# A change to a kernel

A Trainium2 kernel in raw Bass. Each change is traced through the code before it is run; then its result is given, and at the end why.

## The inputs

From the reference program:

~~~python
D_MODEL = 1024
BATCH = 1
SEQ = 256
DEPTH = 2
CHUNK = 64
Q_BLOCK = 128
N_A_LAYERS = DEPTH // 2
N_B_LAYERS = DEPTH - N_A_LAYERS
DIFF_HEADS = 8
DIFF_HEAD_DIM = D_MODEL // (2 * DIFF_HEADS)
DIFF_V_DIM = 2 * DIFF_HEAD_DIM
SB_HEADS = 16
SB_HEAD_DIM = D_MODEL // SB_HEADS
PEER_HEADS = 8
PEER_N_KEYS = 128
PEER_N_EXPERTS = PEER_N_KEYS * PEER_N_KEYS
PEER_TOPK = 16
PEER_QUERY_DIM = 128
PEER_HALF = PEER_QUERY_DIM // 2
PEER_TOKEN_BLOCK = 128
ROPE_THETA = 10000.0
LN_EPS = 1e-5
RMS_EPS = 1e-5
DEEPNORM_ALPHA = (2.0 * DEPTH) ** 0.25
DEEPNORM_BETA = (8.0 * DEPTH) ** -0.25
N_A_LAYERS_2 = DEPTH // 2
N_B_LAYERS_2 = DEPTH - N_A_LAYERS_2
D_FF = 2816
RMS_EPS_2 = 1e-6
RWKV_HEAD = 64
RWKV_HEADS = D_MODEL // RWKV_HEAD
DECAY_LORA = 64
AAA_LORA = 64
GATE_LORA = 128
GN_EPS = 64e-5
ATT_HEAD = 64
Q_HEADS = D_MODEL // ATT_HEAD
KV_HEADS = 4
GROUP = Q_HEADS // KV_HEADS
WINDOW = 128
BLOCK = 128
KV_WIDTH = KV_HEADS * ATT_HEAD
MASK_VALUE = -1e30
def setup_inputs(seed=0):
    out = dict(first_inputs(seed))
    for name, value in second_inputs(seed + 1).items():
        if name != "x":
            out[name + "_2"] = value
    return out
def setup_inputs(seed=0):
    import zlib
    import numpy as np
    out = dict(_drawn_inputs(seed))
    spreads = {}
    factors = {'subln_g_a': 2.849, 'rwkv_w1_2': 8.0, 'rwkv_w2_2': 8.0, 'attn_b_q_2': 7.433}
    for name, (base, spread) in spreads.items():
        noise = np.random.default_rng([zlib.crc32(name.encode()), seed]).standard_normal(out[name].shape)
        drawn = base * np.exp(spread * noise) if base else spread * noise
        out[name] = __import__('jax').numpy.asarray(drawn.astype(out[name].dtype))
    for name, factor in factors.items():
        out[name] = (out[name] * factor).astype(out[name].dtype)
    return out
~~~

## The kernel

This version passes the check below. Parts that the changes do not touch are left out, as marked.

~~~python
from contextlib import ExitStack
import math
import numpy as np
import concourse.bass as bass
from concourse import mybir
from concourse.alu_op_type import AluOpType as ALU
ACT = mybir.ActivationFunctionType
AX = mybir.AxisListType.X
F32 = mybir.dt.float32
R32 = mybir.dt.float32r
U32 = mybir.dt.uint32
P = 128
SEQ, D = 256, 1024
TB = SEQ // P
KT = D // P
HALF = 512
# ... lines 17 to 19 left out
HD = 64
DIFF_HEADS, HEADS = 8, 16
LAMBDA_INIT = 0.8 - 0.6 * math.exp(-0.3 * 0)
NKEY, TOPK, PH = 128, 16, 8
D_FF = 2816
FT = D_FF // P
KV_HEADS, GROUP = 4, 4
# ... lines 27 to 83 left out
class Line:
    def __init__(self, sem, engine):
        self.sem, self.engine, self.count, self.seen = sem, engine, 0, {}
    def wait(self, *marks):
        for m in marks:
            if m is None or self.seen.get(id(m.sem), 0) >= m.value:
                continue
            self.seen[id(m.sem)] = m.value
            if self.engine:
                self.engine.wait_ge(m.sem, m.value)
    def last(self):
        return Mark(self.sem, self.count) if self.count else None
    def do(self, make, *after, chain=True):
        self.wait(*after)
        if chain:
            self.wait(self.last())
        self.count += 1
        if self.engine:
            make(self.engine).then_inc(self.sem, 1)
        return self.last()
    def run(self, makes, *after):
        self.wait(*after)
        self.count += 1
        if self.engine:
            for make in makes:
                made = make(self.engine)
            made.then_inc(self.sem, 1)
        return self.last()
    def dma(self, out, in_, sem, value, *after):
        self.wait(*after)
# ... lines 114 to 116 left out
class Ring:
    def __init__(self, slots):
        self.slots, self.free, self.n = slots, [()] * len(slots), 0
    def take(self):
        self.at = self.n % len(self.slots)
        self.n += 1
        return self.slots[self.at], self.free[self.at], self.at
    def give(self, at, *marks):
        self.free[at] = marks
def bcast(ap, axis, n):
    a = ap.unsqueeze(axis)
    shape = list(a.shape)
    shape[axis] = n
    return a.broadcast_to(shape)
class Program:
    RAW, SPLIT = 3, 3
    def __init__(self, nc, dram, out, stages, ctx, placed, which=None, engine=None):
        self.nc, self.dram, self.out, self.ctx, self.placed = nc, dram, out, ctx, placed
# ... lines 135 to 140 left out
        sb = lambda *a: self.sb(ctx, *a)
        self.resid = sb("resid", [P, TB, D], F32)
        self.xt_hi = sb("xt_hi", [P, KT, SEQ], R32)
        self.xt_lo = sb("xt_lo", [P, KT, SEQ], R32)
        self.fixed = sb("fixed", [P, 2 * P], F32)
        self.ident, self.iota = self.fixed[:, 0:P], self.fixed[:, P:2 * P]
        self.chan = sb("chan", [P, N_CH], F32)
        self.raw = [sb(f"w_raw{i}", [P, D], F32) for i in range(self.RAW)]
        self.hi = [sb(f"w_hi{i}", [P, D], R32) for i in range(self.SPLIT)]
        self.lo = [sb(f"w_lo{i}", [P, D], R32) for i in range(self.SPLIT)]
        self.raw_sem = [self.sem(f"w_raw_loaded{i}") for i in range(self.RAW)]
        self.banks = [self.place(ctx, f"bank{i}", lambda: nc.psum_tensor(f"bank{i}", [P, HALF], F32))
                      for i in range(8)]
# ... lines 154 to 157 left out
        self.bank_free = [()] * 8
# ... lines 159 to 164 left out
    def sb(self, ctx, name, shape, dt=F32):
        self.n_names += 1
        name = f"{name}_{self.n_names}"
        return self.place(ctx, name, lambda: self.nc.sbuf_tensor(name, shape, dt))
    def load(self, out, in_, *after):
        self.n_load += 1
        return self.pool.dma(out, in_, self.sem(f"load{self.n_load}"), 16, *after)
# ... lines 172 to 174 left out
    def const(self, ctx, *names):
        got, marks = {}, []
# ... lines 177 to 184 left out
    def join(self):
        lines = (self.pe, self.act, self.dve, self.pool)
        marks = [a.last() for a in lines]
        for a in lines:
            a.wait(*marks)
    def prepare(self):
        n = self.prepared
        self.prepared += 1
        raw, hi, lo = self.raw[n % self.RAW], self.hi[n % self.SPLIT], self.lo[n % self.SPLIT]
# ... lines 194 to 210 left out
    def product_cols(self, name, bank, xh, xl, *after):
        hi, lo, ready = self.piece(name)
        out = self.banks[bank][:, 0:SEQ]
        makes = []
        for k in range(KT):
            wh, wl = hi[:, k * P:(k + 1) * P], lo[:, k * P:(k + 1) * P]
            for w, x in ((wh, xh), (wh, xl), (wl, xh)):
                first, final = not makes, len(makes) == 3 * KT - 1
                makes.append(lambda e, w=w, x=x, k=k, first=first, final=final: e.matmul(
                    out, w, x[:, k, :], start=first, stop=final))
        m = self.pe.run(makes, *ready, *self.bank_free[bank], *after)
        self.used_by(m)
        return m
    def rows_step(self, name, banks, xh, xl, first, final, *after):
        hi, lo, ready = self.piece(name)
        makes = []
        for tb in range(TB):
            sh, sl = xh[:, tb * P:(tb + 1) * P], xl[:, tb * P:(tb + 1) * P]
            for s, w, st, en in ((sh, hi, first, False), (sh, lo, False, False), (sl, hi, False, final)):
                for half in range(2):
                    b = self.banks[banks[tb * 2 + half]]
                    makes.append(lambda e, b=b, s=s, w=w, half=half, st=st, en=en: e.matmul(
                        b[:, :], s, w[:, half * HALF:(half + 1) * HALF], start=st, stop=en))
        free = [m for b in banks for m in self.bank_free[b]] if first else []
        m = self.pe.run(makes, *ready, *free, *after)
        self.used_by(m)
        return m
# ... lines 238 to 241 left out
    def transpose_split(self, src, src_mark, hi, lo, scale=None, tmp=None, dst_free=(), banks=(0, 1, 2, 3)):
        marks = []
        for n in range(KT // 2):
            b = banks[n % len(banks)]
            bank = self.banks[b]
# ... lines 247 to 255 left out
            wide = bank[:, :].rearrange("p (a t) -> p a t", a=2)
# ... lines 257 to 260 left out
            else:
                for i in range(2):
                    sc = scale(2 * n + i)
# ... lines 264 to 276 left out
    def transpose_plain(self, src, src_mark, dst, *after, banks=(4, 5, 6, 7)):
        for n in range(KT // 2):
            b = banks[n % len(banks)]
            bank = self.banks[b]
# ... lines 281 to 292 left out
        return self.transpose_split(self.resid, mark, self.xt_hi, self.xt_lo, dst_free=(self.pe.last(),))
# ... lines 294 to 296 left out
    def layer_norm(self, ctx, y, y_mark, g, b, *row_marks):
        st = self.sb(ctx, f"ln_stats{self.n_load}", [P, TB, 2, 6], F32)
        mv = self.sb(ctx, f"ln_mv{self.n_load}", [P, TB, 2], F32)
        self.dve.wait(y_mark)
        for tb in range(TB):
            for h in range(2):
                m = self.dve.do(lambda e: e.bn_stats(st[:, tb, h, :], y[:, tb, h * HALF:(h + 1) * HALF]))
        for tb in range(TB):
# ... lines 305 to 308 left out
        for tb in range(TB):
            self.dve.do(lambda e: e.tensor_scalar(y[:, tb, :], y[:, tb, :], mv[:, tb, 0:1], mv[:, tb, 1:2],
                                                  ALU.subtract, ALU.mult))
        for tb in range(TB):
            self.dve.do(lambda e: e.tensor_tensor(y[:, tb, :], y[:, tb, :], g[:, :], ALU.mult), *row_marks)
        for tb in range(TB):
# ... lines 315 to 317 left out
        for tb in range(TB):
# ... lines 319 to 322 left out
    def pre_norm(self, ctx, scale, hi, lo, tmp, dst_free=()):
# ... lines 324 to 326 left out
        for tb in range(TB):
            m = self.dve.do(lambda e: e.tensor_scalar(xn[:, tb, :], self.resid[:, tb, :], ss[:, tb:tb + 1], None,
                                                      ALU.mult), m)
        return self.transpose_split(xn, m, hi, lo, scale=scale, tmp=tmp, dst_free=dst_free)
# ... lines 331 to 338 left out
        for tb in range(TB):
# ... lines 340 to 344 left out
    def close_first(self, ctx, y, tag, banks, m):
        g = self.sb(ctx, f"row_g{tag}", [P, D], F32)
        b = self.sb(ctx, f"row_b{tag}", [P, D], F32)
        gm, bm = self.row(f"ln_g{tag}", g[:, :]), self.row(f"ln_b{tag}", b[:, :])
        for tb in range(TB):
            for h in range(2):
                bk = self.banks[banks[tb * 2 + h]]
                m = self.dve.do(lambda e: e.scalar_tensor_tensor(
                    y[:, tb, h * HALF:(h + 1) * HALF], self.resid[:, tb, h * HALF:(h + 1) * HALF], ALPHA,
                    bk[:, :], ALU.mult, ALU.add), m)
                self.bank_free[banks[tb * 2 + h]] = (m,)
        m = self.layer_norm(ctx, y, m, g, b, gm, bm)
        return self.refresh_xt(m)
    def out_rows(self, banks, dst, m, add=None):
        marks = []
        for tb in range(TB):
            for h in range(2):
                bk, d = self.banks[banks[tb * 2 + h]], dst[:, tb, h * HALF:(h + 1) * HALF]
# ... lines 363 to 369 left out
    def start(self):
        x = self.dram["x"].rearrange("(b p) d -> p b d", p=P)
        marks = [self.load(self.resid[:, :, :], x), self.load(self.fixed[:, :], self.dram["fixed"]),
                 self.load(self.chan[:, :], self.dram["chan"])]
        for line in (self.pe, self.act, self.dve, self.pool):
            line.wait(*marks)
        if self.stages[0] in ("diff", "peer0", "stick", "peer1"):
            self.refresh_xt(None)
    def finish(self):
        for tb in range(TB):
            self.pool.wait(self.dve.last())
        m = self.load(self.out.rearrange("(b p) d -> p b d", p=P), self.resid[:, :, :])
        self.pool.wait(m)
    def diff(self):
        with ExitStack() as ctx:
# ... lines 385 to 390 left out
            qt, kt = sb("qt", [P, KT, SEQ]), sb("kt", [P, KT, SEQ])
# ... lines 392 to 401 left out
            marks = []
# ... lines 403 to 420 left out
            a_ring = Ring([sb(f"a{i}", [P, SEQ]) for i in range(3)])
            at_ring = Ring([sb(f"at{i}", [P, SEQ]) for i in range(3)])
            st_ring = Ring([sb(f"st{i}", [P, 8]) for i in range(3)])
            score_bank, turn_bank, out_bank = Ring([0, 1, 2, 3]), Ring([4, 5]), Ring([6, 7])
            for b in range(8):
                self.bank_free[b] = ()
            for tb in range(TB):
                n = (tb + 1) * P
                mask = c["diff_mask"][:, tb * SEQ:tb * SEQ + n]
                for h in range(DIFF_HEADS):
                    s, s_free, s_at = s_ring.take()
                    st, st_free, st_at = st_ring.take()
                    for mp in range(2):
                        bk, b_free, b_at = score_bank.take()
                        bank = self.banks[bk]
                        r = slice(mp * HD, (mp + 1) * HD)
                        pm = self.pe.run([lambda e: e.matmul(bank[:, 0:n], qt[r, h, tb * P:(tb + 1) * P],
                                                             kt[r, h, 0:n], start=True, stop=True)], *b_free)
                        d = self.dve.do(lambda e: e.scalar_tensor_tensor(
                            s[:, mp, 0:n], bank[:, 0:n], scale, mask, ALU.mult, ALU.add), pm, *s_free, *st_free,
                            chain=False)
                        score_bank.give(b_at, d)
                    d = self.dve.do(lambda e: e.tensor_reduce(st[:, 0:2], s[:, :, 0:n], AX, ALU.max, negate=True), d)
                    for mp in range(2):
                        a = self.act.do(lambda e: e.activation(s[:, mp, 0:n], s[:, mp, 0:n], ACT.Exp,
                                                               bias=st[:, mp:mp + 1], accum_out=st[:, 2 + mp:3 + mp]),
                                        d, chain=False)
                    av, a_free, a_at = a_ring.take()
                    self.dve.do(lambda e: e.reciprocal(st[:, 4:6], st[:, 2:4]), a)
# ... lines 450 to 453 left out
                    d = self.dve.do(lambda e: e.scalar_tensor_tensor(av[:, 0:n], s[:, 1, 0:n], st[:, 6:7],
                                                                     av[:, 0:n], ALU.mult, ALU.add))
                    s_ring.give(s_at, d)
                    st_ring.give(st_at, d)
                    self.values(av, d, n, tb, h, a_ring, a_at, at_ring, turn_bank, out_bank,
                                v[:, :, h * P:(h + 1) * P], o)
            self.join()
            ss = sb("ss", [P, TB * DIFF_HEADS])
            ov = o[:, :, :].rearrange("p b (h d) -> p (b h) d", d=P)
            sq = q[:, :, :].rearrange("p b (h d) -> p (b h) d", d=P)
            self.dve.do(lambda e: e.tensor_tensor(sq, ov, ov, ALU.mult))
            self.dve.do(lambda e: e.tensor_reduce(ss[:, :], sq, AX, ALU.add))
            m = self.dve.do(lambda e: e.tensor_scalar(ss[:, :], ss[:, :], 1.0 / P, RMS_EPS, ALU.mult, ALU.add))
            m = self.inv_sqrt(ss[:, :], m)
            self.dve.do(lambda e: e.tensor_scalar(ss[:, :], ss[:, :], 1.0 - LAMBDA_INIT, None, ALU.mult))
            self.dve.do(lambda e: e.tensor_tensor(ov, ov, bcast(ss[:, :], 2, P), ALU.mult))
            m = self.dve.do(lambda e: e.tensor_tensor(ov, ov, bcast(small[:, 256:384], 1, TB * DIFF_HEADS), ALU.mult))
            marks = self.transpose_split(o, m, ot_hi, ot_lo)
            m = self.product_rows("w_o_a", (4, 5, 6, 7), ot_hi, ot_lo, *marks)
            self.close_first(ctx, k, "00", (4, 5, 6, 7), m)
            self.join()
    def values(self, av, av_mark, n, tb, h, a_ring, a_at, at_ring, turn_bank, out_bank, v, o):
        at, at_free, at_at = at_ring.take()
        tk, t_free, t_at = turn_bank.take()
        tbank = self.banks[tk]
        t = self.pe.run([lambda e, i=i: e.transpose(tbank[:, i * P:(i + 1) * P], av[:, i * P:(i + 1) * P], self.ident)
                         for i in range(n // P)], av_mark, *t_free)
        a_ring.give(a_at, t)
        a = self.act.do(lambda e: e.activation(at[:, 0:n], tbank[:, 0:n], ACT.Copy), t, *at_free, chain=False)
        turn_bank.give(t_at, a)
        ok, o_free, o_at = out_bank.take()
        obank = self.banks[ok]
        w = v.shape[-1]
        m = self.pe.run([lambda e, i=i: e.matmul(obank[:, 0:w], at[:, i * P:(i + 1) * P], v[:, i, :],
                                                 start=i == 0, stop=i == n // P - 1) for i in range(n // P)],
                        a, *o_free)
# ... lines 490 to 632 stand in the diff
            self.bank_free[b] = ()
        hidden = {}
        turn = 0
        def hid(i):
            nonlocal turn
            banks = []
            for _ in range(n_up):
                b = turn % 4
                turn += 1
                m = self.product_cols(up, b, xh, xl, *(after if i == 0 else ()))
                banks.append(b)
            bk = [self.banks[b] for b in banks]
            (g, ring, at), d, freed = activate(i, bk[0] if n_up == 1 else bk, m)
            for b in banks:
                self.bank_free[b] = (freed,)
            (gh, gl), gh_free, gh_at = gh_ring.take()
            a = self.act.do(lambda e: e.activation(gh[:, :], g[:, :], ACT.Copy), d, *gh_free, chain=False)
            d = self.dve.do(lambda e: e.tensor_tensor(gl[:, :], g[:, :], gh[:, :].bitcast(F32), ALU.subtract), a,
                            *gh_free, chain=False)
            ring.give(at, d)
            hidden[i] = (gh, gl, gh_at, a, d)
        hid(0)
        for i in range(tiles):
            if i + 1 < tiles:
                hid(i + 1)
            gh, gl, gh_at, a, d = hidden.pop(i)
            m = self.rows_step(down, (4, 5, 6, 7), gh[:, :], gl[:, :], i == 0, i == tiles - 1, a, d)
            gh_ring.give(gh_at, m)
        return m
    def stick(self):
        with ExitStack() as ctx:
            sb = lambda name, shape, dt=F32: self.sb(ctx, "sk_" + name, shape, dt)
            c, cm = self.const(ctx, "sb_keep", "sb_drop")
            self.dve.wait(*cm)
            kt, qt = sb("kt", [P, KT, SEQ]), sb("qt", [P, KT, SEQ])
            v, y, o = sb("v", [P, TB, D]), sb("y", [P, TB, D]), sb("o", [P, TB, D])
            ot_hi, ot_lo = sb("ot_hi", [P, KT, SEQ], R32), sb("ot_lo", [P, KT, SEQ], R32)
            last = (self.act.last(), self.dve.last())
            for j in range(KT):
                b = j % 4
                m = self.product_cols("kv_k", b, self.xt_hi, self.xt_lo, *last)
                a = self.act.do(lambda e: e.activation(kt[:, j, :], self.banks[b][:, 0:SEQ], ACT.Copy), m, chain=False)
                self.bank_free[b] = (a,)
            m = self.product_rows("kv_v", (4, 5, 6, 7), self.xt_hi, self.xt_lo)
            self.out_rows((4, 5, 6, 7), v, m)
            for j in range(KT):
                b = j % 4
                m = self.product_cols("sb_q", b, self.xt_hi, self.xt_lo)
                a = self.act.do(lambda e: e.activation(qt[:, j, :], self.banks[b][:, 0:SEQ], ACT.Copy), m, chain=False)
                self.bank_free[b] = (a,)
            self.join()
            scale = HD ** -0.5
            l_ring = Ring([sb(f"l{i}", [P, SEQ]) for i in range(3)])
            c_ring = Ring([sb(f"c{i}", [P, SEQ]) for i in range(3)])
            a_ring = Ring([sb(f"a{i}", [P, SEQ]) for i in range(3)])
            at_ring = Ring([sb(f"at{i}", [P, SEQ]) for i in range(3)])
            ones = sb("ones", [P, SEQ])
            self.dve.do(lambda e: e.memset(ones[:, :], 1.0))
            score_bank, turn_bank, out_bank = Ring([0, 1, 2, 3]), Ring([4, 5]), Ring([6, 7])
            for tb in range(TB):
                n = (tb + 1) * P
                keep, drop = (c[x][:, tb * SEQ:tb * SEQ + n] for x in ("sb_keep", "sb_drop"))
                for h in range(HEADS):
                    r = slice((h % 2) * HD, (h % 2 + 1) * HD)
                    bk, b_free, b_at = score_bank.take()
                    z = self.banks[bk]
                    pm = self.pe.run([lambda e: e.matmul(z[:, 0:n], qt[r, h // 2, tb * P:(tb + 1) * P],
                                                         kt[r, h // 2, 0:n], start=True, stop=True)], *b_free)
                    l, l_free, l_at = l_ring.take()
# ... lines 702 to 722 left out
            marks = self.transpose_split(o, self.act.last(), ot_hi, ot_lo)
# ... lines 724 to 726 left out
    def ffn(self, layer, which):
        tag = f"{layer}{which}"
        with ExitStack() as ctx:
            tmp = self.sb(ctx, f"ff_tmp{tag}", [P, KT, SEQ], F32)
            marks = self.pre_norm(ctx, lambda j: self.ch("pre", (layer * 3 + 2 * which) * 8 + j), self.xt_hi,
                                  self.xt_lo, tmp, (self.pe.last(),))
            g_ring = Ring([self.sb(ctx, f"ff_g{tag}{i}", [P, SEQ], F32) for i in range(2)])
            gh_ring = Ring([(self.sb(ctx, f"ff_hi{tag}{i}", [P, SEQ], R32),
                             self.sb(ctx, f"ff_lo{tag}{i}", [P, SEQ], R32)) for i in range(2)])
            def activate(i, banks, m):
                g, g_free, g_at = g_ring.take()
                a = self.act.do(lambda e: e.activation(g[:, :], banks[0][:, 0:SEQ], ACT.Silu), m, *g_free,
                                chain=False)
                d = self.dve.do(lambda e: e.tensor_tensor(g[:, :], banks[1][:, 0:SEQ], g[:, :], ALU.mult), a, m,
                                chain=False)
                return (g, g_ring, g_at), d, d
# ... lines 743 to 747 left out
    def swa_kv(self):
        ctx = self.ctx
        self.k_sh = self.sb(ctx, "k_shared", [P, KV_HEADS, SEQ], F32)
        self.v_sh = self.sb(ctx, "v_shared", [P, TB, 256], F32)
        with ExitStack() as ctx:
# ... lines 753 to 756 left out
            marks = self.pre_norm(ctx, lambda j: self.ch("kv_g", j), self.xt_hi, self.xt_lo, tmp, (self.pe.last(),))
# ... lines 758 to 762 left out
            for p in range(2):
                hi, lo, ready = self.piece("kv2_v")
# ... lines 765 to 782 left out
    def swa(self):
        with ExitStack() as ctx:
# ... lines 785 to 790 left out
            tmp, qt = sb("tmp", [P, KT, SEQ]), sb("qt", [P, KT, SEQ])
            o, y = sb("o", [P, TB, D]), sb("y", [P, TB, D])
            ot_hi, ot_lo = sb("ot_hi", [P, KT, SEQ], R32), sb("ot_lo", [P, KT, SEQ], R32)
            marks = self.pre_norm(ctx, lambda j: self.ch("pre", 4 * 8 + j), self.xt_hi, self.xt_lo, tmp,
# ... lines 795 to 801 left out
            self.dve.wait(*cm)
# ... lines 803 to 808 left out
            score_bank, turn_bank, out_bank = Ring([0, 1, 2, 3]), Ring([4, 5]), Ring([6, 7])
            for tb in range(TB):
                n = (tb + 1) * P
                mask = c["swa_mask"][:, tb * SEQ:tb * SEQ + n]
                for h in range(HEADS):
                    r = slice((h % 2) * HD, (h % 2 + 1) * HD)
                    g = h // GROUP
                    bk, b_free, b_at = score_bank.take()
                    bank = self.banks[bk]
# ... lines 818 to 841 left out
            marks = self.transpose_split(o, self.act.last(), ot_hi, ot_lo)
# ... lines 843 to 851 left out
    def mix_split(self, i, u, xx, xm, *after):
        m = self.mix(i, u, xx, xm, *after)
        free = self.pe.last()
# ... lines 855 to 857 left out
    def rwkv(self):
        dve, act, pe = self.dve, self.act, self.pe
        with ExitStack() as ctx:
# ... lines 861 to 872 left out
            with ExitStack() as c3:
# ... lines 874 to 886 left out
                dve.wait(*rm)
# ... lines 888 to 894 left out
                marks = self.transpose_split(y, m, self.xt_hi, self.xt_lo, dst_free=(pe.last(),))
# ... lines 896 to 899 left out
    def rwkv_inputs(self, ctx, ar, bt, kt, v, g, bonus, carry):
        dve, act, pe = self.dve, self.act, self.pe
        sb = lambda name, shape, dt=F32: self.sb(ctx, "ri_" + name, shape, dt)
        c, cm = self.const(ctx, "pair_ones", "head_ones")
        lora = {}
        for name, shape in (("w1", [P, KT, 64]), ("a1", [P, KT, 64]), ("g1", [P, KT, P]), ("w2", [64, D]),
                            ("a2", [64, D]), ("g2", [P, D])):
# ... lines 907 to 920 left out
        with ExitStack() as c0:
            xm = [self.sb(c0, f"ri_xm{i}", [P, KT, SEQ]) for i in range(2)]
            pe.wait(*cm)
# ... lines 924 to 1027 left out
    def rwkv_chunks(self, ctx, ar, bt, kt, v, y, carry):
        dve, act, pe = self.dve, self.act, self.pe
        sb = lambda name, shape, dt=F32: self.sb(ctx, "rc_" + name, shape, dt)
        c, cm = self.const(ctx, "gram_mask", "levels")
        dve.wait(*cm)
# ... lines 1033 to 1040 left out
        for tb in range(TB):
            ts = slice(tb * P, (tb + 1) * P)
            grams = []
            for h in range(HEADS):
                r, j, b = slice((h % 2) * HD, (h % 2 + 1) * HD), h // 2, h % 8
                bank = self.banks[b]
# ... lines 1047 to 1058 left out
            ident = bcast(self.ident, 1, 4)
            for level in range(LEVELS):
                lm = bcast(c["levels"][:, level * P:(level + 1) * P], 1, 4)
                for q in range(G4):
                    hs = slice(4 * q, 4 * q + 4)
                    prev = state_marks[q]
                    wide = lambda bank: bank[:, :].rearrange("p (h t) -> p h t", h=4)
# ... lines 1066 to 1100 left out
                    d2 = dve.do(lambda e: e.tensor_tensor(inv_t[:, hs, :], inv_t[:, hs, :], wide(b2), ALU.add),
                                m2, pe.last(), chain=False)
                    self.bank_free[i2] = (d2,)
                    state_marks[q] = (d2, d3)
            self.join()
            for b in range(8):
                self.bank_free[b] = ()
            def heads_product(banks, terms):
                makes = []
                for h in range(HEADS):
                    o = self.banks[banks[h % 2]][:, (h // 2) * HD:(h // 2 + 1) * HD]
                    ops = [t(h) for t in terms]
                    for i, (a, b) in enumerate(ops):
                        makes.append(lambda e, o=o, a=a, b=b, i=i, n=len(ops): e.matmul(
# ... lines 1115 to 1119 left out
            m = pe.run(heads_product((0, 1), [lambda h: (gram[:, h, 1, 0, :], vh(h))] + by_state(0)))
# ... lines 1121 to 1123 left out
            for e_ in range(2):
                a = act.do(lambda e: e.activation(z4[:, :, e_, :], self.banks[e_][:, :].rearrange(
                    "p (j i) -> p j i", i=HD), ACT.Copy), m)
            m = pe.run(heads_product((2, 3), [lambda h: (inv_t[:, h, :], z[:, h, :])]), a)
            for e_ in range(2):
                a = act.do(lambda e: e.activation(u4[:, :, e_, :], self.banks[2 + e_][:, :].rearrange(
                    "p (j i) -> p j i", i=HD), ACT.Copy), m)
            m = pe.run(heads_product((4, 5), [lambda h: (gram[:, h, 1, 1, :], vh(h)),
                                              lambda h: (gram[:, h, 0, 1, :], u[:, h, :])] + by_state(1)), a)
            for e_ in range(2):
                a = act.do(lambda e: e.activation(y4[:, :, e_, :], self.banks[4 + e_][:, :].rearrange(
                    "p (j i) -> p j i", i=HD), ACT.Copy), m)
            if tb == 0:
                self.join()
                for w, x in ((0, bt), (1, kt)):
                    for n in range(2):
                        b = self.banks[2 * w + n]
                        m = pe.run([lambda e, i=i: e.transpose(b[:, i * P:(i + 1) * P], x[:, 4 * n + i, ts], self.ident)
                                    for i in range(4)])
                        a = act.do(lambda e: e.activation(nat[:, w, 4 * n:4 * n + 4, :],
                                                          b[:, :].rearrange("p (k c) -> p k c", k=4), ACT.Copy), m)
                makes = []
                for j in range(KT):
                    o = self.banks[4 + j // 4][:, (j % 4) * P:(j % 4 + 1) * P]
                    uj = u[:, 2 * j:2 * j + 2, :].rearrange("p h i -> p (h i)")
                    makes.append(lambda e, o=o, j=j, uj=uj: e.matmul(o, nat[:, 0, j, :], uj, start=True, stop=False))
                    makes.append(lambda e, o=o, j=j: e.matmul(o, nat[:, 1, j, :], v[:, tb, j * P:(j + 1) * P],
                                                              start=False, stop=True))
                m = pe.run(makes, a)
                for n in range(2):
                    for half in range(2):
                        r = slice(half * HD, (half + 1) * HD)
                        src = self.banks[4 + n][:, :].rearrange("p (k c) -> p k c", k=4)[r, :, half * HD:(half + 1) * HD]
                        dve.do(lambda e: e.tensor_tensor(state[r, 4 * n:4 * n + 4, :], src,
                                                         bcast(carry[r, 4 * n:4 * n + 4], 2, HD), ALU.mult), m)
            self.join()
STAGES = ["diff", "peer0", "stick", "peer1", "ffn00", "rwkv", "ffn01", "kv", "ffn10", "swa", "ffn11"]
def piece_list(dram, stages):
    out = []
    cols = lambda name, a, lo=0, hi=None: [(name, a[i]) for i in range(lo, hi if hi is not None else a.shape[0])]
    def rows(name, a, block=0):
        return [(name, a[k * P:(k + 1) * P, block * D:(block + 1) * D]) for k in range(KT)]
    for s in stages:
        if s == "diff":
            for b in range(3):
                out += rows("qkv", dram["w_qkv"], b)
            out += rows("w_o_a", dram["w_o_a"])
# ... lines 1171 to 1181 stand in the diff
        elif s.startswith("ffn"):
            layer, which = int(s[3]), int(s[4])
            up = dram["ffn_in"][layer, which]
            down = dram["ffn_out"][layer, which]
            pair = lambda i: [("up", up[i]), ("up", up[FT + i])] if i < FT else []
            out += pair(0)
            for i in range(FT):
                out += pair(i + 1) + [("down", down[i * P:(i + 1) * P, :])]
        elif s == "rwkv":
            out += cols("rw_r", dram["rw_rk"], 0, 8) + cols("rw_k", dram["rw_rk"], 8, 16)
            out += rows("rw_v", dram["rw_v"]) + rows("rw_o", dram["rw_o"])
        elif s == "kv":
            out += cols("kv2_k", dram["kv2_k"]) + cols("kv2_v", dram["kv2_v"])
        elif s == "swa":
            out += cols("sw_q", dram["sw_q"]) + rows("sw_o", dram["sw_o"])
    return out
def build(nc, dram, out, stages=tuple(STAGES)):
    placed = {}
    with ExitStack() as ctx:
        go_through(Program(nc, dram, out, stages, ctx, placed))
        block = ctx.enter_context(nc.Block())
        @block.tensor
        def _(e):
            go_through(Program(nc, dram, out, stages, ctx, placed, "tensor", e))
        @block.scalar
        def _(e):
            go_through(Program(nc, dram, out, stages, ctx, placed, "scalar", e))
        @block.vector
        def _(e):
            go_through(Program(nc, dram, out, stages, ctx, placed, "vector", e))
        @block.gpsimd
        def _(e):
            go_through(Program(nc, dram, out, stages, ctx, placed, "gpsimd", e))
        @block.sync
        def _(e):
            go_through(Program(nc, dram, out, stages, ctx, placed, "sync", e))
def go_through(prog):
    prog.pieces = piece_list(prog.dram, prog.stages)
# ... lines 1220 to 1237 left out
def stationary_pieces(w):
    n = w.shape[-1]
    return w.reshape(KT, P, n // P, P).transpose(2, 1, 0, 3).reshape(n // P, P, D)
def lay_out(i):
# ... lines 1242 to 1245 left out
    bk = a["b_kv_2"][:256].reshape(KV_HEADS, 1, HD)
    consts, fixed = constants()
    keys = a["peer_sub_keys"]
    kd = np.zeros((DEPTH, 2, HD, PH, 2, NKEY), np.float32)
# ... lines 1250 to 1282 left out
def kernel(**inputs):
# ... lines 1284 to 1287 left out
    dram = {k[3:]: nc.dram_tensor(k, v.shape, F32, kind="ExternalInput").ap() for k, v in arrays.items()}
# ... lines 1289 to 1292 left out
~~~

## The check

Each version is built for the chip and then run in the instruction-level simulator with its race detector on. The run must end, and the outputs must be finite and agree with the reference within bounds. A version can fail by a data race, a semaphore race, a deadlock, NaN or inf, wrong values, a read of memory that it has not written, or a refusal by the build. The simulator fills memory that was never written with NaN and refuses most reads of bytes that still belong to an earlier tile.

## Change 1, to the kernel above

~~~diff
--- before.py
+++ after.py
@@ -490,143 +490,189 @@
         at_ring.give(at_at, m)
         a = self.act.do(lambda e: e.activation(o[:, tb, h * w:(h + 1) * w], obank[:, 0:w], ACT.Copy), m, chain=False)
         out_bank.give(o_at, a)
-    def top16(self, lists, vals, idx, n_lists):
+    def top16(self, lists, vals, idx, n_lists, cost):
         dve = self.dve
-        for half in range(2):
-            lo, hi = half * 8, half * 8 + 8
-            first, found = [], []
+        for lo, hi in ((0, 8), (8, 16)):
+            top, found = [], []
             for i in range(n_lists):
-                first.append(dve.do(lambda e: e.max(vals[:, i, lo:hi], lists[:, i, :]), chain=(half == 0 and i == 0)
-                                    or (half == 1 and i == 0)))
+                top.append(dve.do(lambda e: e.max(vals[:, i, lo:hi], lists[:, i, :]), chain=i == 0))
+                yield cost
             for i in range(n_lists):
                 found.append(dve.do(lambda e: e.max_index(idx[:, i, lo:hi], vals[:, i, lo:hi], lists[:, i, :]),
-                                    first[i], chain=False))
-            if half == 0:
+                                    top[i], chain=False))
+                yield cost
+            if lo == 0:
                 for i in range(n_lists):
                     dve.do(lambda e: e.match_replace(lists[:, i, :], vals[:, i, lo:hi], lists[:, i, :], FLT_MIN),
                            found[i], chain=False)
-        return dve.last()
+                    yield cost
     def peer(self, layer):
-        tag = f"{layer}1"
-        with ExitStack() as slots_ctx:
-            slot = self.sb(slots_ctx, f"pr_slot{layer}", [P, 3, SEQ], F32)
-            with ExitStack() as ctx:
-                sb = lambda name, shape, dt=F32: self.sb(ctx, f"pr{layer}_" + name, shape, dt)
-                qt = sb("qt", [P, PH, SEQ])
-                keys = sb("keys", [P, PH, 2 * NKEY])
-                km = self.load(keys[:, :, :], self.dram["keys"][layer])
-                marks = []
-                for h in range(PH):
-                    b = h % 4
-                    m = self.product_cols("pq", b, self.xt_hi, self.xt_lo, self.act.last(), self.dve.last())
-                    a = self.act.do(lambda e: e.activation(qt[:, h, :], self.banks[b][:, 0:SEQ], ACT.Copy), m,
+        EARLY = 72
+        with ExitStack() as ctx:
+            slot = self.sb(ctx, "pr_slot", [P, 3, SEQ], F32)
+            early = self.sb(ctx, "pr_early", [P, EARLY, SEQ], F32)
+            with ExitStack() as c1:
+                top = self.top_experts(c1, layer, slot)
+                next(top)
+                spent = 0.0
+                for i in range(EARLY):
+                    b = i % 4
+                    m = self.product_cols("u", b, self.xt_hi, self.xt_lo)
+                    a = self.act.do(lambda e: e.activation(early[:, i, :], self.banks[b][:, 0:SEQ], ACT.Gelu), m,
                                     chain=False)
                     self.bank_free[b] = (a,)
-                    marks.append(a)
-                sc = [sb(f"scores{tb}", [P, 2 * PH, NKEY]) for tb in range(TB)]
-                cand = sb("cand", [P, PH, TOPK * TOPK])
-                eq = sb("eq", [P, PH, TOPK * TOPK])
-                vals, idx = sb("vals", [P, 2 * PH, TOPK]), sb("idx", [P, 2 * PH, TOPK], U32)
-                idxf = sb("idxf", [P, 2 * PH, TOPK])
-                gs, gi = sb("gs", [P, PH, TOPK]), sb("gi", [P, PH, TOPK], U32)
-                gab, gabf = sb("gab", [P, PH, TOPK], U32), sb("gabf", [P, PH, TOPK])
-                sel = sb("sel", [P, 3, PH * TOPK])
-                den = sb("den", [P, PH])
-                score_bank = Ring([4, 5, 6, 7])
-                for tb in range(TB):
-                    for h in range(PH):
-                        bk, b_free, b_at = score_bank.take()
-                        bank = self.banks[bk]
-                        m = self.pe.run([lambda e: e.matmul(bank[:, 0:2 * NKEY], qt[:, h, tb * P:(tb + 1) * P],
-                                                            keys[:, h, :], start=True, stop=True)],
-                                        marks[h], km, *b_free, *self.bank_free[bk])
-                        a = self.act.do(lambda e: e.activation(
-                            sc[tb][:, 2 * h:2 * h + 2, :], bank[:, 0:2 * NKEY].rearrange("p (c k) -> p c k", c=2),
-                            ACT.Copy), m, chain=False)
-                        score_bank.give(b_at, a)
-                        self.bank_free[bk] = (a,)
-                    ready = a
-                    self.dve.wait(ready)
-                    self.top16(sc[tb], vals, idx, 2 * PH)
-                    self.dve.do(lambda e: e.tensor_copy(idxf[:, :, :], idx[:, :, :]))
-                    v4 = vals[:, :, :].rearrange("p (h c) k -> p h c k", c=2)
-                    i4 = idxf[:, :, :].rearrange("p (h c) k -> p h c k", c=2)
-                    c4 = cand[:, :, :].rearrange("p h (a b) -> p h a b", a=TOPK)
-                    e4 = eq[:, :, :].rearrange("p h (a b) -> p h a b", a=TOPK)
-                    self.dve.do(lambda e: e.tensor_tensor(c4, bcast(v4[:, :, 0, :], 3, TOPK),
-                                                          bcast(v4[:, :, 1, :], 2, TOPK), ALU.add))
-                    m = self.top16(cand, gs, gi, PH)
-                    gate = sel[:, 2, :].rearrange("p (h k) -> p h k", h=PH)
-                    m = self.dve.do(lambda e: e.tensor_tensor(gate, gs[:, :, :], bcast(gs[:, :, 0], 2, TOPK),
-                                                              ALU.subtract))
-                    a = self.act.do(lambda e: e.activation(gate, gate, ACT.Exp), m)
-                    self.dve.do(lambda e: e.tensor_reduce(den[:, :], gate, AX, ALU.add), a)
-                    self.dve.do(lambda e: e.reciprocal(den[:, :], den[:, :]))
-                    self.dve.do(lambda e: e.tensor_tensor(gate, gate, bcast(den[:, :], 2, TOPK), ALU.mult))
-                    iota16 = bcast(bcast(self.iota[:, 0:TOPK], 1, TOPK), 1, PH)
-                    for half in range(2):
-                        op, by = ((ALU.logical_shift_right, 4), (ALU.bitwise_and, 15))[half]
-                        self.dve.do(lambda e: e.tensor_scalar(gab[:, :, :], gi[:, :, :], by, None, op))
-                        self.dve.do(lambda e: e.tensor_copy(gabf[:, :, :], gab[:, :, :]))
-                        self.dve.do(lambda e: e.tensor_tensor(e4, bcast(gabf[:, :, :], 3, TOPK), iota16,
-                                                              ALU.is_equal))
-                        self.dve.do(lambda e: e.tensor_tensor(e4, e4, bcast(i4[:, :, half, :], 2, TOPK), ALU.mult))
-                        m = self.dve.do(lambda e: e.tensor_reduce(
-                            sel[:, half, :].rearrange("p (h k) -> p h k", h=PH), e4, AX, ALU.add))
-                    bank = self.banks[0]
-                    t = self.pe.run([lambda e, i=i: e.transpose(bank[:, i * P:(i + 1) * P], sel[:, i, :], self.ident)
-                                     for i in range(3)], m, *self.bank_free[0])
-                    a = self.act.do(lambda e: e.activation(
-                        slot[:, :, tb * P:(tb + 1) * P], bank[:, 0:3 * P].rearrange("p (i t) -> p i t", i=3),
-                        ACT.Copy), t)
-                    self.bank_free[0] = (a,)
-                    self.dve.wait(t)
+                    spent -= 1550.0
+                    while spent < 0:
+                        spent += next(top, 1e9)
+                for _ in top:
+                    pass
                 self.join()
-            with ExitStack() as gctx:
-                gates = self.sb(gctx, f"gates{layer}", [P, NKEY, SEQ], F32)
-                with ExitStack() as ctx:
-                    N = 4
-                    hot_ring = Ring([(self.sb(ctx, f"hot_i{layer}{i}", [P, N, P], F32),
-                                      self.sb(ctx, f"hot_j{layer}{i}", [P, N, P], F32)) for i in range(2)])
-                    g_bank = Ring([0, 1, 2, 3])
-                    for t0 in range(0, SEQ, N):
-                        (hi_, hj), h_free, h_at = hot_ring.take()
-                        for i in range(N):
-                            t = t0 + i
-                            self.dve.do(lambda e: e.tensor_scalar(
-                                hi_[:, i, :], self.iota, slot[:, 0, t:t + 1], None, ALU.is_equal), *h_free,
-                                chain=False)
-                            d = self.dve.do(lambda e: e.tensor_scalar(
-                                hj[:, i, :], self.iota, slot[:, 1, t:t + 1], slot[:, 2, t:t + 1], ALU.is_equal,
-                                ALU.mult), chain=False)
-                        bk, b_free, b_at = g_bank.take()
-                        bank = self.banks[bk]
-                        m = self.pe.run([lambda e, i=i, bank=bank: e.matmul(bank[:, i * P:(i + 1) * P], hj[:, i, :],
-                                                                            hi_[:, i, :], start=True, stop=True)
-                                         for i in range(N)], d, *b_free)
-                        hot_ring.give(h_at, m)
-                        a = self.act.do(lambda e: e.activation(
-                            gates[:, :, t0:t0 + N].rearrange("p i t -> p t i"),
-                            bank[:, :].rearrange("p (t i) -> p t i", t=N), ACT.Copy), m, chain=False)
-                        g_bank.give(b_at, a)
-                    self.join()
-                with ExitStack() as ctx:
-                    g_ring = Ring([self.sb(ctx, f"act{layer}{i}", [P, SEQ], F32) for i in range(2)])
-                    gh_ring = Ring([(self.sb(ctx, f"act_hi{layer}{i}", [P, SEQ], R32),
-                                     self.sb(ctx, f"act_lo{layer}{i}", [P, SEQ], R32)) for i in range(2)])
-                    def activate(i, bank, m):
-                        g, g_free, g_at = g_ring.take()
-                        a = self.act.do(lambda e: e.activation(g[:, :], bank[:, 0:SEQ], ACT.Gelu), m, *g_free,
-                                        chain=False)
-                        d = self.dve.do(lambda e: e.tensor_tensor(g[:, :], g[:, :], gates[:, i, :], ALU.mult), a,
-                                        chain=False)
-                        return (g, g_ring, g_at), d, a
-                    m = self.dense_pair("u", "v", NKEY, 1, activate, gh_ring)
-                    self.join()
-            with ExitStack() as ctx:
-                y = self.sb(ctx, f"pr_y{layer}", [P, TB, D], F32)
-                self.close_first(ctx, y, tag, (4, 5, 6, 7), m)
+            late = self.sb(ctx, "pr_late", [P, NKEY - EARLY, SEQ], F32)
+            with ExitStack() as c2:
+                N = 4
+                hot_ring = Ring([(self.sb(c2, f"hot_i{i}", [P, N, P], F32), self.sb(c2, f"hot_j{i}", [P, N, P], F32))
+                                 for i in range(2)])
+                g_bank = Ring([0, 1, 2, 3])
+                def multiply_in(t0, wide, b_at, a):
+                    mine = early[:, :, t0:t0 + N].rearrange("p i t -> p t i")
+                    d = self.dve.do(lambda e: e.tensor_tensor(mine, mine, wide[:, :, 0:EARLY], ALU.mult), a,
+                                    chain=False)
+                    g_bank.give(b_at, d)
+                waiting = None
+                for t0 in range(0, SEQ, N):
+                    (hi_, hj), h_free, h_at = hot_ring.take()
+                    for i in range(N):
+                        t = t0 + i
+                        self.dve.do(lambda e: e.tensor_scalar(
+                            hi_[:, i, :], self.iota, slot[:, 0, t:t + 1], None, ALU.is_equal), *h_free,
+                            chain=False)
+                        d = self.dve.do(lambda e: e.tensor_scalar(
+                            hj[:, i, :], self.iota, slot[:, 1, t:t + 1], slot[:, 2, t:t + 1], ALU.is_equal,
+                            ALU.mult), chain=False)
+                    bk, b_free, b_at = g_bank.take()
+                    bank = self.banks[bk]
+                    m = self.pe.run([lambda e, i=i: e.matmul(bank[:, i * P:(i + 1) * P], hj[:, i, :],
+                                                             hi_[:, i, :], start=True, stop=True)
+                                     for i in range(N)], d, *b_free)
+                    hot_ring.give(h_at, m)
+                    wide = bank[:, :].rearrange("p (t i) -> p t i", t=N)
+                    a = self.act.do(lambda e: e.activation(late[:, :, t0:t0 + N].rearrange("p i t -> p t i"),
+                                                           wide[:, :, EARLY:], ACT.Copy), m, chain=False)
+                    if waiting:
+                        multiply_in(*waiting)
+                    waiting = (t0, wide, b_at, a)
+                multiply_in(*waiting)
+                gated = self.dve.last()
                 self.join()
+            with ExitStack() as c3:
+                g_ring = Ring([self.sb(c3, f"pr_g{i}", [P, SEQ], F32) for i in range(2)])
+                marks = [gated] * EARLY
+                for i in range(EARLY, NKEY):
+                    b = i % 4
+                    m = self.product_cols("u", b, self.xt_hi, self.xt_lo)
+                    g, g_free, g_at = g_ring.take()
+                    a = self.act.do(lambda e: e.activation(g[:, :], self.banks[b][:, 0:SEQ], ACT.Gelu), m, *g_free,
+                                    chain=False)
+                    self.bank_free[b] = (a,)
+                    d = self.dve.do(lambda e: e.tensor_tensor(late[:, i - EARLY, :], late[:, i - EARLY, :], g[:, :],
+                                                              ALU.mult), a, chain=False)
+                    g_ring.give(g_at, d)
+                    marks.append(d)
+                gh_ring = Ring([(self.sb(c3, f"act_hi{i}", [P, SEQ], R32), self.sb(c3, f"act_lo{i}", [P, SEQ], R32))
+                                for i in range(2)])
+                split = {}
+                def split_acts(i):
+                    g = early[:, i, :] if i < EARLY else late[:, i - EARLY, :]
+                    (gh, gl), free, at = gh_ring.take()
+                    a = self.act.do(lambda e: e.activation(gh[:, :], g, ACT.Copy), marks[i], *free, chain=False)
+                    d = self.dve.do(lambda e: e.tensor_tensor(gl[:, :], g, gh[:, :].bitcast(F32), ALU.subtract), a,
+                                    *free, chain=False)
+                    split[i] = (gh, gl, at, a, d)
+                split_acts(0)
+                for i in range(NKEY):
+                    if i + 1 < NKEY:
+                        split_acts(i + 1)
+                    gh, gl, at, a, d = split.pop(i)
+                    m = self.rows_step("v", (4, 5, 6, 7), gh[:, :], gl[:, :], i == 0, i == NKEY - 1, a, d)
+                    gh_ring.give(at, m)
+                self.join()
+        with ExitStack() as ctx:
+            y = self.sb(ctx, "pr_y", [P, TB, D], F32)
+            self.close_first(ctx, y, f"{layer}1", (4, 5, 6, 7), m)
+            self.join()
+    def top_experts(self, ctx, layer, slot):
+        sb = lambda name, shape, dt=F32: self.sb(ctx, "pr_" + name, shape, dt)
+        qt = sb("qt", [P, PH, SEQ])
+        keys = sb("keys", [P, PH, 2 * NKEY])
+        km = self.load(keys[:, :, :], self.dram["keys"][layer])
+        sc = [sb(f"scores{tb}", [P, 2 * PH, NKEY]) for tb in range(TB)]
+        cand = sb("cand", [P, PH, TOPK * TOPK])
+        eq = sb("eq", [P, PH, TOPK * TOPK])
+        vals, idx = sb("vals", [P, 2 * PH, TOPK]), sb("idx", [P, 2 * PH, TOPK], U32)
+        idxf = sb("idxf", [P, 2 * PH, TOPK])
+        gs, gi = sb("gs", [P, PH, TOPK]), sb("gi", [P, PH, TOPK], U32)
+        gab, gabf = sb("gab", [P, PH, TOPK], U32), sb("gabf", [P, PH, TOPK])
+        sel = sb("sel", [P, 3, PH * TOPK])
+        den = sb("den", [P, PH])
+        ready = [None] * TB
+        for h in range(PH):
+            b = h % 4
+            m = self.product_cols("pq", b, self.xt_hi, self.xt_lo, self.act.last(), self.dve.last())
+            a = self.act.do(lambda e: e.activation(qt[:, h, :], self.banks[b][:, 0:SEQ], ACT.Copy), m, chain=False)
+            self.bank_free[b] = (a,)
+            for tb in range(TB):
+                bk = 4 + (2 * h + tb) % 4
+                bank = self.banks[bk]
+                m = self.pe.run([lambda e: e.matmul(bank[:, 0:2 * NKEY], qt[:, h, tb * P:(tb + 1) * P],
+                                                    keys[:, h, :], start=True, stop=True)],
+                                a, km, *self.bank_free[bk])
+                ready[tb] = self.act.do(lambda e: e.activation(
+                    sc[tb][:, 2 * h:2 * h + 2, :], bank[:, 0:2 * NKEY].rearrange("p (c k) -> p c k", c=2),
+                    ACT.Copy), m, chain=False)
+                self.bank_free[bk] = (ready[tb],)
+        yield 0.0
+        turned = None
+        v4 = vals[:, :, :].rearrange("p (h c) k -> p h c k", c=2)
+        i4 = idxf[:, :, :].rearrange("p (h c) k -> p h c k", c=2)
+        c4 = cand[:, :, :].rearrange("p h (a b) -> p h a b", a=TOPK)
+        e4 = eq[:, :, :].rearrange("p h (a b) -> p h a b", a=TOPK)
+        gate = sel[:, 2, :].rearrange("p (h k) -> p h k", h=PH)
+        iota16 = bcast(bcast(self.iota[:, 0:TOPK], 1, TOPK), 1, PH)
+        for tb in range(TB):
+            self.dve.wait(ready[tb])
+            yield from self.top16(sc[tb], vals, idx, 2 * PH, 250.0)
+            self.dve.do(lambda e: e.tensor_copy(idxf[:, :, :], idx[:, :, :]))
+            self.dve.do(lambda e: e.tensor_tensor(c4, bcast(v4[:, :, 0, :], 3, TOPK), bcast(v4[:, :, 1, :], 2, TOPK),
+                                                  ALU.add))
+            yield 2600.0
+            yield from self.top16(cand, gs, gi, PH, 400.0)
+            m = self.dve.do(lambda e: e.tensor_tensor(gate, gs[:, :, :], bcast(gs[:, :, 0], 2, TOPK), ALU.subtract),
+                            turned)
+            a = self.act.do(lambda e: e.activation(gate, gate, ACT.Exp), m)
+            yield 300.0
+            for half in range(2):
+                op, by = ((ALU.logical_shift_right, 4), (ALU.bitwise_and, 15))[half]
+                self.dve.do(lambda e: e.tensor_scalar(gab[:, :, :], gi[:, :, :], by, None, op))
+                self.dve.do(lambda e: e.tensor_copy(gabf[:, :, :], gab[:, :, :]))
+                yield 600.0
+                self.dve.do(lambda e: e.tensor_tensor(e4, bcast(gabf[:, :, :], 3, TOPK), iota16, ALU.is_equal))
+                yield 2300.0
+                self.dve.do(lambda e: e.tensor_tensor(e4, e4, bcast(i4[:, :, half, :], 2, TOPK), ALU.mult))
+                yield 2300.0
+                self.dve.do(lambda e: e.tensor_reduce(sel[:, half, :].rearrange("p (h k) -> p h k", h=PH), e4, AX,
+                                                      ALU.add), turned)
+                yield 2300.0
+            self.dve.do(lambda e: e.tensor_reduce(den[:, :], gate, AX, ALU.add), a)
+            self.dve.do(lambda e: e.reciprocal(den[:, :], den[:, :]))
+            m = self.dve.do(lambda e: e.tensor_tensor(gate, gate, bcast(den[:, :], 2, TOPK), ALU.mult))
+            yield 900.0
+            bank = self.banks[7]
+            turned = self.pe.run([lambda e, i=i: e.transpose(bank[:, i * P:(i + 1) * P], sel[:, i, :], self.ident)
+                                  for i in range(3)], m, *self.bank_free[7])
+            a = self.act.do(lambda e: e.activation(
+                slot[:, :, tb * P:(tb + 1) * P], bank[:, 0:3 * P].rearrange("p (i t) -> p i t", i=3), ACT.Copy),
+                turned, chain=False)
+            self.bank_free[7] = (a,)
     def dense_pair(self, up, down, tiles, n_up, activate, gh_ring, xh=None, xl=None, after=()):
         xh, xl = xh or self.xt_hi, xl or self.xt_lo
         for b in range(4):
@@ -1171,11 +1217,8 @@
         elif s.startswith("peer"):
             layer = int(s[4])
             out += cols("pq", dram["peer_q"][layer])
-            up = cols("u", dram["peer_u"][layer])
-            down = [("v", dram["peer_v"][layer, i * P:(i + 1) * P, :]) for i in range(NKEY)]
-            out.append(up[0])
-            for i in range(NKEY):
-                out += up[i + 1:i + 2] + [down[i]]
+            out += cols("u", dram["peer_u"][layer])
+            out += [("v", dram["peer_v"][layer, i * P:(i + 1) * P, :]) for i in range(NKEY)]
         elif s == "stick":
             out += cols("kv_k", dram["kv_k"]) + rows("kv_v", dram["w_kv"], 1) + cols("sb_q", dram["sb_q"])
             out += rows("w_o_b", dram["w_o_b"])
~~~

### Trace

1. The hunks.
- `top16`: becomes a generator with `yield cost`; the same DVE instructions and waits.
- `peer`: new tiles `early` [128, 72, 256] and `late` [128, 56, 256] replace `gates`. The first 72 "u" products (banks 0–3) are interleaved with `top_experts`. The gates are multiplied into `early` by DVE from PSUM and copied into `late` by ACT. The remaining 56 "u" products and all 128 "v" steps (banks 4–7) follow, without `dense_pair`.
- `top_experts`: score matmuls go to bank `4 + (2*h+tb) % 4`; the `sel` transpose moves from bank 0 to bank 7; `self.dve.wait(t)` is replaced by the mark `turned`; the `den` block moves after the index loop.
- `piece_list`: the order is now pq, all u, all v.

2. Piece order. `next(top)` runs all 8 "pq" products before its first `yield 0.0`. Then come u for i = 0..71, u for 72..127, v for 0..127. The generator takes no piece after its first yield, so consumption matches the list.

3. Does SBUF fit? Persistent per partition: `resid` 8 KiB, `xt_hi`/`xt_lo` 16, `fixed` 1, raw 12, hi/lo 24, giving 61 KiB plus `chan`, whose width is not printed.
- Phase c1: `slot` 3, `early` 72, qt 8, keys 8, scores 16, cand 8, eq 8, vals/idx/idxf 3, gs/gi/gab/gabf 2, sel 1.5, den 32 B: about 129.5, total about 190.5 KiB.
- Phase c2: 3 + 72 + 56 + hot 8 = 139, total 200 KiB. The passing code held 3 + 128 + 8 = 139 in the same phase, so the peak is no higher.
- Phase c3: 131 + g 2 + gh 4 = 137, total 198 KiB.
The Trainium skill, SBUF — State Buffer, gives about 208 KiB usable. Release order is nested: c1 closes before `late`, c2 and c3 close before `late`, `early`, `slot`. The `sb` method appends `n_names`, so names without the layer stay distinct.

4. Generator and budget loop. The cost per tb is 80×250 + 2600 + 40×400 + 300 + 2×7500 + 900 = 54800, so 109600 for both. The loop spends 72×1550 = 111600, so the generator ends near i = 70, and `next(top, 1e9)` returns the default. `do` and `run` call `make` at once, so the loop variables are current. Every engine pass follows the same arithmetic, so the counts agree.

5. Can the interleave deadlock? Each wait is on a mark of an instruction already emitted in the Python order, and each engine issues in that order. ACT's `Exp` waits on DVE's subtract, which depends on `ready[tb]` and `turned`, both emitted earlier. No wait points forward, so no cycle forms.

6. Banks 0–3 in c1. The first u product on bank 0 waits `bank_free[0]`, the `qt` copy of h = 4; product i waits the Gelu of i−4. Score banks: h = 0 uses 4 and 5, h = 1 uses 6 and 7, h = 2 returns to 4 behind `bank_free[4] = (ready[tb],)`. The matmul waits `a` for `qt[:, h]` and `km` for keys. Bank 7: the tb = 0 transpose waits the h = 7, tb = 1 score copy; the tb = 1 transpose waits the first `slot` copy through `self.bank_free[7] = (a,)`. `dve.wait(ready[tb])` names the h = 7 copy, and the counter reaching that value covers the earlier ACT copies.

7. `top16` and reuse across tb. The first `max` of each half has `chain=i == 0`, waiting the last DVE instruction, which covers the `gate` multiply for tb = 1 and the last `match_replace` for the second half. The printed lines of the early loop show no other DVE work in c1, only PE and ACT; the bodies of `piece` and `prepare` are left out. `max_index` waits `top[i]`, `match_replace` waits `found[i]`. The following `tensor_copy` chains.

8. The removed `self.dve.wait(t)`. Does tb = 1 overwrite `sel` while PE transposes it? The first write is the `gate` subtract, which waits `turned`; the reduces into `sel[:, half]` come later and name `turned` too. `den`'s reduce waits `a`, still the `Exp` mark, because `a` is local to the generator. The transpose waits `m`, the last chained DVE instruction, which follows both reduces. The `slot` copy has `chain=False`, writes its own tb columns and waits `turned`. `join` then orders `slot` and `early` before c2.

9. Phase c2, bank sharing. Would ACT and DVE read one bank at once? The Trainium skill, PSUM — Partial Sum Buffer, says two readers on one bank and quadrant collide even on disjoint columns. `multiply_in` waits `a`, the ACT copy from that bank, before reading `wide[:, :, 0:EARLY]`. By trip:
- t0 = 0: bank 0, ACT copy a0, nothing multiplied yet.
- t0 = 4: bank 1, then the multiply of bank 0, `give(0, d)`.
- t0 = 16: bank 0 is taken again; its `b_free` was given at t0 = 4 and implies a0 done.
- t0 = 252: bank 3; the final `multiply_in` runs after the loop.
The PE write was waited by ACT before `a`, so it is ordered before the DVE read. Shapes: `mine` is [128, 4, 72] against [128, 4, 72]; the `late` view is [128, 4, 56] against `wide[:, :, 72:]`. There is one PSUM input, which is legal. Successive multiplies touch disjoint token columns. `late` reuses c1's bytes after the `join`, and its 64 copies cover all 256 columns. The hot tiles wait `h_free`.

10. Phase c3. Tiles reuse c2's bytes after a `join`. i = 72 uses bank 0 with an old `bank_free`, closed by that `join`; i = 76 waits the Gelu of 72. The Gelu into `g` waits `g_free`, the multiply of i−2. The multiply into `late[:, i-72]` waits `a`. `marks` has 72 + 56 entries, so `marks[i]` is that multiply. `split_acts(i)`: ACT waits `marks[i]` and `free`; the DVE subtract waits `a`, which itself followed `marks[i]`. With two slots, split 2 is taken at i = 1, after `give` of step 0. `rows_step` with `first` waits `bank_free[4..7]`; `start` is set once per bank, and the u products never touch 4–7.

11. Values. The matmul gives out[j, i] with `hj` stationary, so `wide[p, t, i]` is the gate for expert tile i, as `gates[:, i, t]` was. The result is Gelu(u_i) × gate in both halves, with the product commuted for `late`. `close_first` runs after `join` and reads banks 4–7 behind `m`. The bodies of `piece` and `used_by` are left out.

12. Weighing. No fault was found. The riskiest new access is DVE's read of a bank that ACT also reads, closed by the `a` argument in `multiply_in` and by `g_bank.give(b_at, d)`. Space peaks at the passing version's level. The version is expected to pass.

Verdict before the run: it passes the check (chance of passing: 85 in 100).

### Result

The version passed the check.

## Why change 1 passed

A near version failed with a data race:

~~~text
PsumBankConflict: PSUM bank conflict (core 0): Activation READ(bank0) and the earlier DVE READ(bank0) both use PSUM bank 0, partitions 0-31, and nothing orders them: the earlier instruction is DVE instruction #563 and engine Activation is only synchronized with DVE instructions through #562.
Prior Instruction I-28707 : DVE TensorTensor wait:S[tensor_done]>=215 out=[dt.float32@pr_early_48_set:[[18432, 128], [1, 4], [256, 72]]] in=[dt.float32@pr_early_48_set:[[18432, 128], [1, 4], [256, 72]], dt.float32@bank0_set:[[512, 128], [128, 4], [1, 72]]] op=AluOpType.mult  update:S[vector_done]++1
[cut]
~~~

From that version to this one:

~~~diff
--- before.py
+++ after.py
@@ -534,4 +534,10 @@
                                  for i in range(2)])
                 g_bank = Ring([0, 1, 2, 3])
+                def multiply_in(t0, wide, b_at, a):
+                    mine = early[:, :, t0:t0 + N].rearrange("p i t -> p t i")
+                    d = self.dve.do(lambda e: e.tensor_tensor(mine, mine, wide[:, :, 0:EARLY], ALU.mult), a,
+                                    chain=False)
+                    g_bank.give(b_at, d)
+                waiting = None
                 for t0 in range(0, SEQ, N):
                     (hi_, hj), h_free, h_at = hot_ring.take()
@@ -548,14 +554,13 @@
                     m = self.pe.run([lambda e, i=i: e.matmul(bank[:, i * P:(i + 1) * P], hj[:, i, :],
                                                              hi_[:, i, :], start=True, stop=True)
-                                     for i in range(N)], d, *b_free, *self.bank_free[bk])
+                                     for i in range(N)], d, *b_free)
                     hot_ring.give(h_at, m)
                     wide = bank[:, :].rearrange("p (t i) -> p t i", t=N)
-                    mine = early[:, :, t0:t0 + N].rearrange("p i t -> p t i")
                     a = self.act.do(lambda e: e.activation(late[:, :, t0:t0 + N].rearrange("p i t -> p t i"),
                                                            wide[:, :, EARLY:], ACT.Copy), m, chain=False)
-                    d = self.dve.do(lambda e: e.tensor_tensor(mine, mine, wide[:, :, 0:EARLY], ALU.mult), m,
-                                    chain=False)
-                    g_bank.give(b_at, a, d)
-                    self.bank_free[bk] = (a, d)
+                    if waiting:
+                        multiply_in(*waiting)
+                    waiting = (t0, wide, b_at, a)
+                multiply_in(*waiting)
                 gated = self.dve.last()
                 self.join()
~~~

The most exposed place is the gate loop in `peer`, where each PSUM bank gets two readers: ACT copies `wide[:, :, EARLY:]` into `late`, and DVE multiplies `wide[:, :, 0:EARLY]` into `early`. The columns are disjoint, but the Trainium skill, PSUM — Partial Sum Buffer, states that two engines on one bank and quadrant collide, read against read and on disjoint columns too.

The line that keeps it right is the wait on `a` in `multiply_in`: DVE reads the bank only after ACT's copy has completed. `g_bank.give(b_at, d)` then holds the next matmul into that bank until the multiply ends, which also covers the copy.

In the near version both readers waited only on the matmul mark `m`. The message shows this: the DVE TensorTensor I-28707 reads `bank0_set` and writes `pr_early_48_set` with only `wait:S[tensor_done]>=215`, and Activation is synchronized with DVE through #562 while the multiply is #563. The Activation instruction is cut from the message; it is likely the copy into `late`. Message and skill page agree. The kernel before the change had ACT as the only reader there.

Deferring the multiply by one trip through `waiting` is not what orders the readers; a version with the wait on `a` and no deferral is not run. The pass is a simulator result only.

On a chip. No chip run of this version is shown, and a pass in the simulator leaves that open.

The trace in hindsight. Step 9 decided it: it asked whether ACT and DVE read one bank together and closed that with the wait on `a` and `g_bank.give(b_at, d)`; step 12 ranked this access riskiest. The costs 54800, 109600 and 111600 and the totals 190.5, 200 and 198 KiB recount. Step 3 rested on the unprinted width of `chan` and on persistent tiles in left-out lines; steps 2 and 11 rested on the unprinted bodies of `piece` and `used_by`. Step 7's claim that the early loop uses only PE and ACT held for the printed lines alone: `piece` and the left-out lines of `prepare` do not show the engines that fill `hi` and `lo`; its waits hold either way, since a chained wait on a later DVE instruction covers the earlier ones. The pass settles these for the build and the simulator: the space fits, and the new piece order is consumed without deadlock or race.

To carry over. When a change splits the evacuation of one PSUM bank and quadrant between ACT and DVE, check that the second reader is ordered after the first, as by a wait on the first reader's mark or a later mark of that engine, and not only after the matmul, even where their columns are disjoint. Check too that the bank's free mark covers both reads.
